# A change to a kernel

A Trainium2 kernel in raw Bass. Each change is traced through the code before it is run; then its result is given, and at the end why.

## The inputs

From the reference program:

~~~python
D_MODEL = 1024
BATCH = 1
SEQ = 256
DEPTH = 2
N_MIXERS = 3
GRID_W = 64
Q_BLOCK = 128
EPS = 1e-6
D_FF = 2816
FFN_RES = 0.5
DIFF_HEAD_DIM = 64
DIFF_HEADS = D_MODEL // (2 * DIFF_HEAD_DIM)
ROPE_THETA = 500000.0
ROPE_DIMS = DIFF_HEAD_DIM // 4
NA_HEAD_DIM = 64
NA_HEADS = D_MODEL // NA_HEAD_DIM
NA_WIN_H = 8
NA_WIN_W = 16
GQA_HEAD_DIM = 64
GQA_Q_HEADS = D_MODEL // GQA_HEAD_DIM
GQA_KV_HEADS = GQA_Q_HEADS // 4
AXIAL_THETA = 10000.0
N_A = len(range(0, DEPTH, N_MIXERS))
N_B = len(range(1, DEPTH, N_MIXERS))
N_C = len(range(2, DEPTH, N_MIXERS))
DEPTH_2 = 1
HEAD_DIM = 64
N_MOBA_HEADS = 8
N_FOX_HEADS = 8
MOBA_WIDTH = N_MOBA_HEADS * HEAD_DIM
FOX_WIDTH = N_FOX_HEADS * HEAD_DIM
MOBA_BLOCK = 256
MOBA_TOPK = 3
Q_CHUNK = 128
ROPE_DIM = HEAD_DIM // 4
D_FF_2 = 11 * D_MODEL // 4
CONV_WIDTH = 3
NORM_EPS = 1e-6
N_BRANCH = 2
NEG_INF = -1e30
IN_SPLITS = (MOBA_WIDTH, MOBA_WIDTH, MOBA_WIDTH, FOX_WIDTH, FOX_WIDTH, FOX_WIDTH, N_FOX_HEADS, N_BRANCH * D_MODEL)
def setup_inputs(seed=0):
    out = dict(first_inputs(seed))
    for name, value in second_inputs(seed + 1).items():
        if name != "x":
            out[name + "_2"] = value
    return out
def setup_inputs(seed=0):
    import zlib
    import numpy as np
    out = dict(_drawn_inputs(seed))
    spreads = {}
    factors = {'attn_norm_g_2': 8.0,
     'b_forget_2': 8.0,
     'b_gate_2': 5.538,
     'moba_q_norm_g_2': 8.0,
     'moba_k_norm_g_2': 8.0,
     'fox_q_norm_g_2': 8.0,
     'fox_k_norm_g_2': 8.0,
     'ffn_norm_g_2': 6.829,
     'ffn_conv_b_2': 8.0}
    for name, (base, spread) in spreads.items():
        noise = np.random.default_rng([zlib.crc32(name.encode()), seed]).standard_normal(out[name].shape)
        drawn = base * np.exp(spread * noise) if base else spread * noise
        out[name] = __import__('jax').numpy.asarray(drawn.astype(out[name].dtype))
    for name, factor in factors.items():
        out[name] = (out[name] * factor).astype(out[name].dtype)
    return out
~~~

## The kernel

This version passes the check below. Parts that the changes do not touch are left out, as marked.

~~~python
from contextlib import ExitStack
import concourse.bass as bass
from concourse import mybir
F32 = mybir.dt.float32
F32R = mybir.dt.float32r
ALU = mybir.AluOpType
ACT = mybir.ActivationFunctionType
AX_X = mybir.AxisListType.X
P = 128
S = 256
NT = S // P
D = 1024
KT = D // P
F = 2816
FC = 256
NCH = F // FC
FT = F // P
RING = 6
DMA2 = 32
UP = KT // 2
# ... lines 21 to 23 left out
GW = 64
GR = S // GW
NAH = 16
# ... lines 27 to 29 left out
SPLIT = (0, 1, 3, 4, 5, 7, 8, 11)
XB = [sum(8 if q in SPLIT else 4 for q in range(r)) for r in range(12)]
C_ID, C_ROPE, C_WIN, C_CAUS, C_TRI, C_FLIP, C_HEAD, C_END = 0, 128, 192, 256, 384, 896, 1024, 1032
B_ATTN, B_FFN, B_SUB, B_CONV, B_END = 0, 8, 16, 17, 17 + 4 * 22
def build(nc, x, norm_g, ffn1_wg, ffn1_wu, ffn1_wd, ffn2_wg, ffn2_wu, ffn2_wd, diff_w_in, diff_w_out,
# ... lines 35 to 39 left out
    with ctx:
# ... lines 41 to 45 left out
        whi = sb("whi", [P, RING, 2, 512], F32R)
        wlo = sb("wlo", [P, RING, 2, 512], F32R)
        h = sb("h", [P, NT, D])
        xhi = sb("xhi", [P, KT, S], F32R)
        xlo = sb("xlo", [P, KT, S], F32R)
        thi = sb("thi", [P, 2, S], F32R)
        tlo = sb("tlo", [P, 2, S], F32R)
# ... lines 53 to 57 left out
        sqa = sb("sqa", [P, D])
        aux = sb("aux", [P, 8192])
        gpost = sb("gpost", [P, D])
        ex = sb("ex", [P, 3, 2, S])
# ... lines 62 to 73 left out
        ssx = sb("ssx", [P, NT])
# ... lines 75 to 95 left out
        ident = cst[:, C_ID:C_ID + P]
# ... lines 97 to 107 left out
        nab = aux[:, :].rearrange("p (t h c) -> p t h c", t=NT, h=NAH)
        gates = aux[:, 0:4096].rearrange("p (t c) -> p t c", t=NT)
# ... lines 110 to 115 stand in the diff
        scratch = nc.dram_tensor("rpb_scratch", (240, 127), F32, kind="Internal").ap()
        s_dma = [sem(f"unit_landed{i}") for i in range(RING)]
        s_hi = sem("hi_done")
        s_lo = sem("lo_done")
        s_used = sem("unit_used")
# ... lines 121 to 124 left out
        s_yt = sem("y_bank_done")
# ... lines 126 to 131 left out
        s_src = sem("xt_source_ready")
        s_tr = sem("xt_transposed")
        s_xh = sem("xt_hi")
        s_xl = sem("xt_lo")
        s_ssx = sem("pre_norm_sum")
# ... lines 137 to 140 left out
        s_hth = sem("hidden_hi")
        s_htl = sem("hidden_lo")
# ... lines 143 to 198 left out
        def bank(b, t=0, w=2):
# ... lines 200 to 202 left out
        def slot(n0):
            return n0 % RING
        def load(sp, n0, it, dsts_srcs):
            s = slot(n0)
            sp.wait_ge(s_lo, n0 + 1 + RING * it)
            for dst, src in dsts_srcs(raw[:, s]):
                sp.dma_start(dst, src).then_inc(s_dma[s], 16)
        def hi(act, n0, it=0):
            if isinstance(it, int) and n0 + RING * it >= N_UNITS:
                return
            s = slot(n0)
            act.wait_ge(s_dma[s], DMA2 * (n0 // RING + 1) + DMA2 * it)
            act.wait_ge(s_used, n0 + 1 + RING * it)
            nc.scalar.copy(whi[:, s], raw[:, s]).then_inc(s_hi, 1)
        def lo(dve, n0, it=0):
            if isinstance(it, int) and n0 + RING * it >= N_UNITS:
                return
            s = slot(n0)
            dve.wait_ge(s_hi, n0 + 1 + RING * it)
            nc.vector.tensor_tensor(wlo[:, s], raw[:, s], whi[:, s].bitcast(F32), ALU.subtract).then_inc(s_lo, 1)
        def mm3(outs, ahi, alo, s, i, start, stop):
            last = None
            for t in range(NT):
# ... lines 226 to 228 left out
                last = nc.tensor.matmul(outs[t], alo[:, c], whi[:, s, i], start=False, stop=stop)
            return last
        def rounded_first(pe, r, ins, s):
            pe.wait_ge(s_xh, XB[r] + 1)
            for i, (k, outs, start) in enumerate(ins):
                for t in range(NT):
                    c = slice(t * P, (t + 1) * P)
                    nc.tensor.matmul(outs[t], xhi[:, k, c], whi[:, s, i], start=start, stop=False)
                    nc.tensor.matmul(outs[t], xhi[:, k, c], wlo[:, s, i], start=False, stop=False)
            pe.wait_ge(s_xl, XB[r] + 1)
            for i, (k, outs, start) in enumerate(ins):
# ... lines 240 to 285 stand in the diff
            for i in range(2):
                k = 2 * j + i
                last = mm3([ps[:, b] for b in banks], xhi[:, k], xlo[:, k], s, i, k == 0, k == KT - 1)
            last.then_inc(s_used, 1)
        def row_unit(pe, n0, it, ahi, alo, base, start, stop, between=None):
            s = slot(n0)
            pe.wait_ge(s_lo, RING + n0 + 1 + RING * it)
            for i in range(2):
                last = mm3([ps[:, base + i], ps[:, base + 2 + i]], ahi, alo, s, i, start, stop)
                if i == 0 and between is not None:
                    between()
            last.then_inc(s_used, 1)
        def last_rows(pe, n0, acts, base, ready=None):
            for u in range(2):
                pe.wait_ge(s_lo, RING + n0 + u + 1)
            for idx, u in ((0, 0), (1, 0), (0, 1), (1, 1), (2, 0), (2, 1), (3, 0), (3, 1)):
                t, i = idx // 2, idx % 2
                c = slice(t * P, (t + 1) * P)
                ahi, alo = acts[u]
                if idx == 0 and u == 1 and ready is not None:
                    pe.wait_ge(*ready)
# ... lines 307 to 309 left out
                last = nc.tensor.matmul(o, alo[:, c], whi[:, w, i], start=False, stop=u == 1)
                if idx == 3:
                    last.then_inc(s_used, 1)
                elif u == 1:
                    last.then_inc(s_yt, 1)
        def y_bank(eng, yt, last, idx):
            if idx < 3:
                eng.wait_ge(s_yt, 3 * (yt - 1) + idx + 1)
            else:
                eng.wait_ge(s_used, used(last))
        def keep_warm(pe, count, out_):
            for _ in range(count):
                nc.tensor.matmul(out_, ident, ident, start=True, stop=True)
        def xt_pe(pe, r, src, reverse=False, base=Z):
            if base == Y:
                pe.wait_ge(s_src, 4 * r)
            for t in range(NT):
                if t:
                    keep_warm(pe, 6, ps[:, base + 3, P:2 * P])
                for k in range(KT):
# ... lines 330 to 333 left out
                    ins = nc.tensor.matmul(o, a, flip, start=True, stop=True) if reverse else nc.tensor.transpose(o, a, ident)
                    if t == NT - 1 and k % 2 == 1:
                        ins.then_inc(s_tr, 1)
        def split_act(act, r, gain, t, b):
            act.wait_ge(s_tr, 4 * r + 2 * t + b + 1)
            for k in range(4):
                ins = nc.scalar.activation(xhi[:, 4 * b + k, t * P:(t + 1) * P], turned(t, 4 * b + k),
                                           ACT.Copy, scale=gain(4 * b + k))
                if k % 2:
                    ins.then_inc(s_xh, 1)
        def split_dve(dve, r, gain, t, b):
            for k in range(4):
                if k % 2 == 0:
                    dve.wait_ge(s_xh, XB[r] + 4 * t + 2 * b + k // 2 + 1)
                c = slice(t * P, (t + 1) * P)
                ins = nc.vector.scalar_tensor_tensor(
                    out=xlo[:, 4 * b + k, c], in0=turned(t, 4 * b + k), scalar=gain(4 * b + k),
                    in1=xhi[:, 4 * b + k, c].bitcast(F32), op0=ALU.mult, op1=ALU.subtract)
                if k % 2:
                    ins.then_inc(s_xl, 1)
        def xt_act(act, r, gain, late=None, base=Z):
            for b in range(4):
                act.wait_ge(s_tr, 4 * r + b + 1)
                if gain is None:
                    ins = nc.scalar.copy(xhi[:, 2 * b:2 * b + 2, :].rearrange("p k c -> p (k c)"), ps[:, base + b])
                else:
                    for i in range(2):
                        ins = nc.scalar.activation(xhi[:, 2 * b + i], ps[:, base + b, i * S:(i + 1) * S], ACT.Copy,
                                                   scale=gain(2 * b + i))
                ins.then_inc(s_xh, 1)
                if b == 1 and late is not None:
                    hi(act, late)
        def xt_dve(dve, r, gain, late=None, base=Z):
            for b in range(4):
                dve.wait_ge(s_xh, XB[r] + b + 1)
                if gain is None:
                    ins = nc.vector.tensor_tensor(xlo[:, 2 * b:2 * b + 2, :].rearrange("p k c -> p (k c)"), ps[:, base + b],
                                                  xhi[:, 2 * b:2 * b + 2, :].rearrange("p k c -> p (k c)").bitcast(F32),
                                                  ALU.subtract)
                else:
                    for i in range(2):
                        ins = nc.vector.scalar_tensor_tensor(
                            out=xlo[:, 2 * b + i], in0=ps[:, base + b, i * S:(i + 1) * S], scalar=gain(2 * b + i),
                            in1=xhi[:, 2 * b + i].bitcast(F32), op0=ALU.mult, op1=ALU.subtract)
                ins.then_inc(s_xl, 1)
                if b in (1, 3) and late is not None:
                    lo(dve, late - (b == 1))
        def gainA(layer, j):
            return lambda k: gA[:, (layer * 6 + j) * KT + k:(layer * 6 + j) * KT + k + 1]
        def gainB(c0):
# ... lines 384 to 393 stand in the diff
            def done(self, ins):
                ins.then_inc(self.s, 1)
                self.n += 1
                self.eng.wait_ge(self.s, self.n)
        def rstd(steps, out_, ss, n, factor=1.0):
            g = 1.0 / (factor * factor)
            w = out_.shape[-1]
            steps.done(nc.gpsimd.tensor_scalar(out_, ss, g / n, EPS * g, ALU.mult, ALU.add))
            return nc.gpsimd.tensor_tensor(out_, out_, nh[:, 0:w], ALU.pow)
# ... lines 403 to 423 stand in the diff
            pool.wait_ge(s_kz, 2 * m + 1)
            nc.gpsimd.memset(kT1[0:HD], 0.0).then_inc(s_kz, 1)
            pool.wait_ge(s_kz, 2 * m + 2)
        def post_pool(pool, steps, q, factor):
            for t in range(NT):
                pool.wait_ge(s_ssy, 4 * q + 2 * t + 2)
# ... lines 430 to 435 stand in the diff
                cols = [slice(0, 512), slice(512, 1024)]
# ... lines 437 to 458 stand in the diff
                        (dst[:, :, FC:2 * FC], wu.rearrange("(k p) f -> p k f", p=P)[:, 2 * j:2 * j + 2, bass.ds(c * FC, FC)])]
# ... lines 460 to 464 left out
        def ffn_sp(sp, n0, wg, wu, wd, gain=None, after=None):
# ... lines 466 to 474 left out
            if gain is not None:
                post_gain(sp, gain)
            for j in range(2):
                down_unit(sp, n0 + 64 + j, 0, wd, (NCH - 1) * FC + j * P)
# ... lines 479 to 485 stand in the diff
            turn(0)
            gate_up(pe, n0 + 4, 0, range(2, UP))
            def body(it, start):
                pe.wait_ge(s_htl, b + 2 * it + 2)
                if early and not start:
                    row_unit(pe, n0 + 8, it, thi[:, 0], tlo[:, 0], Y, start, False, lambda: turn(it + 1))
                else:
                    row_unit(pe, n0 + 8, it, thi[:, 0], tlo[:, 0], Y, start, False)
# ... lines 494 to 499 stand in the diff
            if early:
                keep_warm(pe, 6, ps[:, Z, 0:P])
            pe.wait_ge(s_htl, b + 2 * NCH - 1)
            last_rows(pe, n0 + 64, [(thi[:, j], tlo[:, j]) for j in range(2)], Y, (s_htl, b + 2 * NCH))
        def rows_used(eng, n0, c, j):
# ... lines 505 to 511 stand in the diff
                for j in range(2):
                    for t in range(NT):
# ... lines 514 to 522 stand in the diff
                    nc.scalar.activation(silu[:, t], ps[:, base + t, 0:FC], ACT.Silu, scale=rx[:, t:t + 1]).then_inc(s_si, 1)
# ... lines 524 to 536 stand in the diff
                for j in range(3):
                    hi(act, n0 + RING + 4 + j, it)
                swish(n0 + 7 + RING * it)
# ... lines 540 to 546 stand in the diff
            def gated(c, base=Z):
                for t in range(NT):
                    dve.wait_ge(s_si, 2 * b + 2 * c + t + 1)
                    nc.vector.scalar_tensor_tensor(out=hs[:, t], in0=ps[:, base + t, FC:2 * FC], scalar=rx[:, t:t + 1],
# ... lines 551 to 562 stand in the diff
                for j in range(3):
                    lo(dve, n0 + RING + 4 + j, it)
                gated(it + 1)
# ... lines 566 to 572 stand in the diff
                for j in range(UP):
# ... lines 574 to 586 left out
        def tops_act(act, n0, units=range(UP)):
            for j in units:
                hi(act, n0 + RING + j)
        def tops_dve(dve, n0, units=range(UP)):
            for j in units:
                lo(dve, n0 + RING + j)
        def evac_act(act, m, n0, e, r, order):
            act.wait_ge(s_used, used(n0 + UP * e + 3))
# ... lines 595 to 598 left out
        def evac_dve(dve, m, n0, e, r, order):
            dve.wait_ge(s_used, used(n0 + UP * e + 3))
            if e == 0:
# ... lines 602 to 609 stand in the diff
                    rounded_first(pe, r, [(0, [ps[:, base + i], ps[:, base + 2 + i]], True) for i in range(2)], slot(n0))
# ... lines 611 to 617 stand in the diff
        B2_ORDER = [0, 1, 3, 4, 2, 5]
        TASKS = [(p, t) for t in range(NT) for p in range(8)]
        NTASK = len(TASKS)
        NEX = 3
# ... lines 622 to 628 left out
        def qk_turn(pe, m, kind, which):
            for bk in range(4):
                if which == 1:
                    pe.wait_ge(s_qta, 4 * m + bk + 1)
                for p in (2 * bk, 2 * bk + 1):
                    c0 = qk_cols(kind, p)[which]
                    for t in range(NT):
                        o = ps[:, Y + bk, (p % 2) * S + t * P:(p % 2) * S + (t + 1) * P]
                        a = qkv[:, t, c0:c0 + P]
                        if kind == "na" and which == 0:
                            ins = nc.tensor.matmul(o, a, flip, start=True, stop=True)
                        else:
                            ins = nc.tensor.transpose(o, a, ident)
                ins.then_inc(s_qt, 1)
# ... lines 643 to 687 left out
            def turn(i):
                p, t = TASKS[i]
                if i == 0:
                    pe.wait_ge(s_qa, 6 * m + 6)
                    pe.wait_ge(s_qv, 6 * m + 6)
                    if kind == "b2":
                        pe.wait_ge(s_g, 8)
                if kind == "diff":
                    pe.wait_ge(s_a, b + i + 1)
                else:
                    pe.wait_ge(s_ex, 2 * (b + i + 1))
                if i >= 2:
                    pe.wait_ge(s_ate, b + i - 1)
                for c in range(1 if kind == "diff" else 2):
                    for st in range(keys(kind, t)):
                        ins = nc.tensor.transpose(ps[:, Z + 2 + i % 2, (2 * c + st) * P:(2 * c + st + 1) * P],
                                                  ex[:, i % NEX, c, st * P:(st + 1) * P], ident)
                ins.then_inc(s_at, 1)
# ... lines 706 to 762 left out
        def attn_dve(dve, steps, m, kind, between):
# ... lines 764 to 787 left out
            for i in range(NTASK + 1):
# ... lines 789 to 807 left out
                if i >= 1 and kind == "diff":
# ... lines 809 to 814 left out
                    nc.vector.scalar_tensor_tensor(out=ex[:, j % NEX, 0], in0=ex[:, j % NEX, 1], scalar=wgt[:, 1:2],
                                                   in1=ex[:, j % NEX, 0], op0=ALU.mult, op1=ALU.add).then_inc(s_a, 1)
# ... lines 817 to 828 left out
        def rope_dve(dve, steps, c0, groups):
            tmp = [qT[:, 0:4, :].rearrange("p k c -> p (k c)")[:, 0:groups * 16].rearrange("p (g c) -> p g c", c=16),
                   qT[:, 4:8, :].rearrange("p k c -> p (k c)")[:, 0:groups * 16].rearrange("p (g c) -> p g c", c=16)]
            for t in range(NT):
# ... lines 833 to 839 left out
                last = nc.vector.tensor_tensor(v[:, :, 0:16], tmp[0], tmp[1], ALU.add)
# ... lines 841 to 857 stand in the diff
                pe.wait_ge(s_ug, 2 * c + 2)
                for g in range(2):
                    for j in range(2):
                        for t in range(NT):
                            ins = nc.tensor.transpose(ps[:, Z + 2 + g, j * S + t * P:j * S + (t + 1) * P],
                                                      ug[:, t, g * FC + j * P:g * FC + (j + 1) * P], ident)
                ins.then_inc(s_ut, 1)
            ffn_pe_with(pe, 4, n0, 11, turn, early=True)
        def conv_ffn_act(act):
            n0 = n["f4"]
            def copy_up(last, base=Z):
                act.wait_ge(s_used, used(last))
                for t in range(NT):
                    nc.scalar.activation(ug[:, t], ps[:, base + t], ACT.Copy, scale=rx[:, t:t + 1]).then_inc(s_ug, 1)
# ... lines 872 to 880 left out
            def hidden(c, j):
                act.wait_ge(s_cc, 2 * c + j + 1)
                rows_used(act, n0, c, j)
                nc.scalar.copy(thi[:, j], cv2[:, j]).then_inc(s_hth, 1)
# ... lines 885 to 892 left out
            def body(it):
                for j in range(3):
                    hi(act, n0 + RING + 4 + j, it)
                copy_up(n0 + 7 + RING * it)
                hi(act, n0 + RING + 7, it)
                conv(it + 1)
                for j in range(2):
                    hidden(it + 1, j)
                    hi(act, n0 + RING + 8 + j, it)
            chunks(act, n0, body)
        def conv_ffn_dve(dve, steps):
# ... lines 904 to 921 left out
            def hidden(c, j):
                dve.wait_ge(s_hth, 2 * b + 2 * c + j + 1)
                nc.vector.tensor_tensor(tlo[:, j], cv2[:, j], thi[:, j].bitcast(F32), ALU.subtract).then_inc(s_htl, 1)
# ... lines 925 to 929 left out
            def body(it):
                for j in range(4):
                    lo(dve, n0 + RING + 4 + j, it)
                conv(it + 1)
                for j in range(2):
                    hidden(it + 1, j)
                    lo(dve, n0 + RING + 8 + j, it)
# ... lines 937 to 944 left out
        N_UNITS = at
# ... lines 946 to 950 left out
        def post_gain(sp, q):
# ... lines 952 to 954 left out
            sp.dma_start(gpost[:], norm_g[i, j:j + 1, :].broadcast_to([P, D])).then_inc(s_gp, 16)
        @block.sync
        def _(sp):
            sp.dma_start(cst[:, 0:P], const_pack[:, 0:P]).then_inc(s_cst, 16)
            sp.dma_start(h[:, 0, 0:512], x[0, 0:P, 0:512]).then_inc(s_x[0], 16)
# ... lines 960 to 966 stand in the diff
            post_gain(sp, 1)
            row_sp(sp, n["out0"], diff_w_out[0], D)
            ffn_sp(sp, n["f1"], *ffn_w[1], 2)
            ffn_sp(sp, n["f2"], *ffn_w[2], 3)
# ... lines 971 to 981 left out
            for idx in range(4):
                t, c = idx // 2, slice((idx % 2) * 512, (idx % 2 + 1) * 512)
                sp.wait_ge(s_src, FINAL_SRC - 3 + idx)
# ... lines 985 to 987 left out
        def _(pool):
            steps = Steps(pool, s_p)
            pool.dma_start(rowsB[B_ATTN:B_ATTN + 8], attn_norm_g_2.rearrange("a (k c) -> (a k) c", c=P)).then_inc(s_rowsB, 16)
            pool.dma_start(rowsB[B_FFN:B_FFN + 8], ffn_norm_g_2.rearrange("a (k c) -> (a k) c", c=P)).then_inc(s_rowsB, 16)
# ... lines 992 to 1004 left out
            for r in range(GR):
                t, half = r // 2, r % 2
                for kr in range(GR):
                    src = bass.AP(scratch.tensor, (7 - r + kr) * 127, [[1, GW], [15 * 127, NAH], [1, GW]])
# ... lines 1009 to 1028 left out
            for i in range(NAP):
                t, rows = i // (NAP // NT), NAH * GR * NT // NAP
                pool.wait_ge(s_used, used(n["f1"] + 3 * i))
# ... lines 1032 to 1041 left out
            pool.dma_start(bgate, b_gate_2.rearrange("a b c -> a (b c)").broadcast_to([P, 2 * D])).then_inc(s_aux2, 16)
# ... lines 1043 to 1055 left out
        def _(act):
            act.dma_start(rowsA, norm_g.rearrange("i j (k c) -> (i j k) c", c=P)).then_inc(s_rows, 16)
            act.wait_ge(s_gT, 1)
            nc.scalar.copy(gA[:], ps[:, Y + 2, 0:96]).then_inc(s_gev, 1)
# ... lines 1060 to 1080 stand in the diff
                    evac_act(act, m, n0, e, r, IN_ORDER)
                if m == 0:
# ... lines 1083 to 1087 left out
                def between(i):
                    if i == 2:
                        evac_act(act, m, n0, 5, r, IN_ORDER)
# ... lines 1091 to 1122 stand in the diff
                tops_act(act, n0 + UP * e)
                evac_act(act, 2, n0, e, 6, B2_ORDER)
            act.wait_ge(s_qa, 16)
            act.wait_ge(s_qv, 16)
            for k in range(4):
                if k == 3:
                    act.wait_ge(s_ss, 5)
                nc.scalar.activation(sq4[k], qkv[:, k // 2, (k % 2) * 1536:(k % 2) * 1536 + D],
                                     ACT.Square).then_inc(s_sq, 1)
# ... lines 1132 to 1141 left out
            nc.scalar.copy(cH, ps[:, Y, 0:S]).then_inc(s_fh, 1)
# ... lines 1143 to 1153 left out
            for g in (0, 1):
                nc.scalar.activation(gates[:, :, g * D:(g + 1) * D], gates[:, :, g * D:(g + 1) * D],
                                     ACT.Sigmoid).then_inc(s_sg, 1)
# ... lines 1157 to 1183 stand in the diff
            dve.wait_ge(s_cst2, 16)
            dve.wait_ge(s_rx, 1)
            ffn_dve(dve, 0, n["f0"])
            post_dve(dve, steps, 0, n["f0"] + 65, 1, gainA(0, 2))
# ... lines 1188 to 1211 left out
            steps.done(nc.vector.tensor_tensor(lam[:, 5:6], lam[:, 3:4], lam[:, 2:3], ALU.subtract))
            steps.done(nc.vector.tensor_scalar(lam[:, 4:5], lam[:, 5:6], -LAM_INIT, None, ALU.add))
            dve.wait_ge(s_gev, 2)
            nc.vector.tensor_scalar(gB[:, B_SUB:B_SUB + 1], gB[:, B_SUB:B_SUB + 1], 1.0 - LAM_INIT, None,
# ... lines 1216 to 1222 stand in the diff
            ffn_dve(dve, 1, n["f1"])
            post_dve(dve, steps, 2, n["f1"] + 65, 4, gainA(1, 0))
            dve.wait_ge(s_rx, 4)
            ffn_dve(dve, 2, n["f2"])
            post_dve(dve, steps, 3, n["f2"] + 65, 5, gainA(1, 2))
            between = qkv_dve(1, n["qkv1"], 4, False)
# ... lines 1229 to 1235 stand in the diff
            ffn_dve(dve, 3, n["f3"])
            post_dve(dve, steps, 5, n["f3"] + 65, 8, gainB(B_ATTN))
            n0, ng = n["qkv2"], n["gates"]
            nc.vector.tensor_copy(identr, ident).then_inc(s_idr, 1)
            nc.vector.tensor_copy(causr, caus).then_inc(s_idr, 1)
            dve.wait_ge(s_wfh, 1)
            nc.vector.tensor_tensor(wfx[:, :, 8:16], wf[:], wfx[:, :, 0:8].bitcast(F32), ALU.subtract).then_inc(s_wfl, 1)
# ... lines 1243 to 1255 left out
            def gate_logits(c):
                dve.wait_ge(s_used, used(ng + UP * c + 3))
# ... lines 1258 to 1296 left out
            nc.vector.tensor_tensor(cB[96:128], cH[96:128].bitcast(F32), ps[96:128, Y, 0:S], ALU.subtract).then_inc(s_fcv, 1)
# ... lines 1298 to 1312 left out
            dve.wait_ge(s_used, used(n["bra"] + 3))
# ... lines 1314 to 1318 left out
            for idx in range(4):
                t, c = idx // 2, slice((idx % 2) * 512, (idx % 2 + 1) * 512)
                y_bank(dve, 7, n["brb"] + 3, idx)
                if idx >= 2:
                    dve.wait_ge(s_src, 36 + idx - 1)
                steps.done(nc.vector.tensor_tensor(sqa[:, c], gates[:, t, D + (idx % 2) * 512:D + (idx % 2 + 1) * 512], ps[:, Y + idx], ALU.mult))
                nc.vector.tensor_tensor(osb[:, t, c], osb[:, t, c], sqa[:, c], ALU.add).then_inc(s_src, 1)
# ... lines 1326 to 1334 stand in the diff
            pe.sem_inc(s_used, RING)
            pe.wait_ge(s_cst, 16)
            keep_warm(pe, 5, ps[:, Y + 3, 0:P])
            pe.wait_ge(s_rows, 16)
            nc.tensor.transpose(ps[:, Y + 2, 0:96], rowsA, ident[0:96, 0:96]).then_inc(s_gT, 1)
# ... lines 1340 to 1346 stand in the diff
                    chunk_pe(pe, m, n0, e, range(UP))
                if kind == "diff":
# ... lines 1349 to 1357 left out
                    if i == 2:
                        chunk_pe(pe, m, n0, 5, range(3, UP))
# ... lines 1360 to 1372 stand in the diff
                    pe.wait_ge(s_qa, 17 + c)
                    pe.wait_ge(s_qv, 17 + c)
# ... lines 1375 to 1378 left out
            def forget_logits(t):
                c = slice(t * P, (t + 1) * P)
                o = ps[:, Y, t * 16:t * 16 + 16]
                for k in range(KT):
                    nc.tensor.matmul(o, xhi[:, k, c], wfx[:, k], start=k == 0, stop=False)
                    ins = nc.tensor.matmul(o, xlo[:, k, c], wfx[:, k], start=False, stop=k == KT - 1)
                ins.then_inc(s_fz, 1)
# ... lines 1386 to 1395 left out
            for t in range(NT):
                ins = nc.tensor.matmul(ps[:, Y, 0:S], lf4[:, t], tri[:, t], start=t == 0, stop=t == NT - 1)
            ins.then_inc(s_fc, 1)
# ... lines 1399 to 1410 left out
            xt_pe(pe, 9, o_sb, base=Y)
            proj_pe(pe, n["bra"], 9, 4, Z, 0, early=False)
# ... lines 1413 to 1419 stand in the diff
    c = np.zeros((P, C_END), np.float32)
    c[:, C_ID:C_ID + P] = np.eye(P, dtype=np.float32)
# ... lines 1422 to 1464 left out
~~~

## The check

Each version is built for the chip and then run in the instruction-level simulator with its race detector on. The run must end, and the outputs must be finite and agree with the reference within bounds. A version can fail by a data race, a semaphore race, a deadlock, NaN or inf, wrong values, a read of memory that it has not written, or a refusal by the build. The simulator fills memory that was never written with NaN and refuses most reads of bytes that still belong to an earlier tile.

## Change 1, to the kernel above

~~~diff
--- before.py
+++ after.py
@@ -110,6 +110,8 @@
         bgate = aux[:, 4096:6144]
         head_row = cst[:, C_HEAD:C_HEAD + 8]
         sq4 = [sqa[:]] + [qT[:, 4 * i:4 * i + 4, :].rearrange("p k c -> p (k c)") for i in range(2)] + [sqa[:]]
+        thiB, tloB = xhi[:, KT - 2:KT], xlo[:, KT - 2:KT]
+        junk = ex[:].rearrange("p a b c -> p (a b c)")[:, 0:D]
         pad = qT[0:120, :, :].rearrange("p k c -> p (k c)")[:, 0:254].rearrange("p (a c) -> p a c", a=2)
         ps = ctx.enter_context(nc.psum_tensor("ps", [P, 8, 512], F32))
         Y, Z = 0, 4
@@ -240,46 +242,67 @@
                 for t in range(NT):
                     last = nc.tensor.matmul(outs[t], xlo[:, k, t * P:(t + 1) * P], whi[:, s, i], start=False, stop=False)
             last.then_inc(s_used, 1)
-        def half_unit(pe, n0, r, j, t):
+        def rounded_part(pe, n0, r, j, t):
             s, c, o = slot(n0 + j), slice(t * P, (t + 1) * P), ps[:, Y + t]
             pe.wait_ge(s_hi, n0 + j + 1)
             pe.wait_ge(s_xh, XB[r] + 4 * t + j + 1)
             for i in range(2):
                 nc.tensor.matmul(o, xhi[:, 2 * j + i, c], whi[:, s, i], start=j == 0 and i == 0, stop=False)
+            pe.wait_ge(s_lo, RING + n0 + j + 1)
+            for i in range(2):
+                nc.tensor.matmul(o, xhi[:, 2 * j + i, c], wlo[:, s, i], start=False, stop=False)
+        def rest_part(pe, n0, r, j, t):
+            s, c, o = slot(n0 + j), slice(t * P, (t + 1) * P), ps[:, Y + t]
             pe.wait_ge(s_xl, XB[r] + 4 * t + j + 1)
             for i in range(2):
-                nc.tensor.matmul(o, xlo[:, 2 * j + i, c], whi[:, s, i], start=False, stop=False)
-            pe.wait_ge(s_lo, RING + n0 + j + 1)
-            for i in range(2):
-                last = nc.tensor.matmul(o, xhi[:, 2 * j + i, c], wlo[:, s, i], start=False, stop=j == UP - 1 and i == 1)
-            if t == NT - 1:
-                last.then_inc(s_used, 1)
+                last = nc.tensor.matmul(o, xlo[:, 2 * j + i, c], whi[:, s, i], start=False, stop=j == UP - 1 and i == 1)
+            return last
         def turned(t, k):
             return ps[:, Z + k // 2, (k % 2) * S + t * P:(k % 2) * S + (t + 1) * P]
-        def turn_half(pe, r, src, t, b):
+        def turn_half(pe, r, t, b):
             if r == 0:
                 pe.wait_ge(s_x[2 if t else b], 16)
             else:
                 pe.wait_ge(s_src, 4 * (r - 1) + 2 * t + b + 1)
             for k in range(4):
-                ins = nc.tensor.transpose(turned(t, 4 * b + k),
-                                          src[:, t, (4 * b + k) * P:(4 * b + k + 1) * P], ident)
+                ins = nc.tensor.transpose(turned(t, 4 * b + k), h[:, t, (4 * b + k) * P:(4 * b + k + 1) * P], ident)
             ins.then_inc(s_tr, 1)
         def first_chunk(pe, n0, r, mid=None):
-            turn_half(pe, r, h, 0, 0)
-            if r == 0:
-                keep_warm(pe, 8, ps[:, Y + 3, 0:P])
-            half_unit(pe, n0, r, 0, 0)
-            turn_half(pe, r, h, 0, 1)
-            half_unit(pe, n0, r, 1, 0)
-            half_unit(pe, n0, r, 2, 0)
-            turn_half(pe, r, h, 1, 0)
+            rounded_part(pe, n0, r, 0, 0)
+            turn_half(pe, r, 0, 1)
+            for j in range(1, UP):
+                rounded_part(pe, n0, r, j, 0)
+            turn_half(pe, r, 1, 0)
             if mid is not None:
                 mid()
-            half_unit(pe, n0, r, 3, 0)
-            turn_half(pe, r, h, 1, 1)
+            rest_part(pe, n0, r, 0, 0)
+            rest_part(pe, n0, r, 1, 0)
+            turn_half(pe, r, 1, 1)
+            rest_part(pe, n0, r, 2, 0)
+            rest_part(pe, n0, r, 3, 0)
             for j in range(UP):
-                half_unit(pe, n0, r, j, 1)
+                rounded_part(pe, n0, r, j, 1)
+                rest_part(pe, n0, r, j, 1).then_inc(s_used, 1)
+        def held_rows(pe, units, base, r):
+            for t in range(NT):
+                c = slice(t * P, (t + 1) * P)
+                for u, (n0, ahi, alo, ready) in enumerate(units):
+                    if t == 0:
+                        pe.wait_ge(s_lo, RING + n0 + 1)
+                        if ready is not None:
+                            pe.wait_ge(*ready)
+                    elif u == len(units) - 1:
+                        turn_half(pe, r, 0, 0)
+                    s, end = slot(n0), u == len(units) - 1
+                    for i in range(2):
+                        o = ps[:, base + 2 * t + i]
+                        nc.tensor.matmul(o, ahi[:, c], whi[:, s, i], start=False, stop=False)
+                        nc.tensor.matmul(o, ahi[:, c], wlo[:, s, i], start=False, stop=False)
+                        last = nc.tensor.matmul(o, alo[:, c], whi[:, s, i], start=False, stop=end)
+                        if end and (t == 0 or i == 0):
+                            last.then_inc(s_yt, 1)
+                    if t == 1:
+                        last.then_inc(s_used, 1)
         def col_unit(pe, n0, it, j, banks):
             s = slot(n0)
             pe.wait_ge(s_lo, RING + n0 + 1 + RING * it)
@@ -384,10 +407,9 @@
             return lambda k: gB[:, c0 + k:c0 + k + 1]
         def gain_sub(k):
             return gB[:, B_SUB:B_SUB + 1]
-        def pre_act(act, r):
-            for t in range(NT):
-                nc.scalar.activation(sqa[:], h[:, t], ACT.Square, accum_out=ssx[:, t:t + 1]).then_inc(s_ssx, 1)
-                act.wait_ge(s_ssx, 2 * r + t + 1)
+        def pre_act(act, r, t):
+            nc.scalar.activation(junk, h[:, t], ACT.Square, accum_out=ssx[:, t:t + 1]).then_inc(s_ssx, 1)
+            act.wait_ge(s_ssx, 2 * r + t + 1)
         class Steps:
             def __init__(self, eng, s):
                 self.eng, self.s, self.n = eng, s, 0
@@ -403,21 +425,26 @@
         def pre_pool(pool, steps, r):
             pool.wait_ge(s_ssx, 2 * r + 2)
             rstd(steps, rx[:], ssx[:], D).then_inc(s_rx, 1)
-        def post_act(act, q, yt, last, factor, r, gain):
+        def next_act(act, r, gain, q, last):
+            split_act(act, r, gain, 0, 1)
+            pre_act(act, q, 0)
+            for b in range(2):
+                split_act(act, r, gain, 1, b)
+            hi(act, last - 1 + RING)
+            pre_act(act, q, 1)
+            hi(act, last + RING)
+        def post_act(act, q, yt, last, factor, r, gain, nq):
             for idx in range(4):
                 t, i = idx // 2, idx % 2
-                if idx == 3:
+                if idx == 2:
+                    hi(act, last - 2 + RING)
                     split_act(act, r, gain, 0, 0)
                 y_bank(act, yt, last, idx)
                 if idx >= 2:
                     act.wait_ge(s_ssy, 4 * q + idx - 1)
                 nc.scalar.activation(sqa[:, i * 512:(i + 1) * 512], ps[:, Y + idx], ACT.Square,
                                      scale=D ** -0.5 / factor, accum_out=ssy[:, t, i:i + 1]).then_inc(s_ssy, 1)
-            split_act(act, r, gain, 0, 1)
-            hi(act, last - 1 + RING)
-            for b in range(2):
-                split_act(act, r, gain, 1, b)
-            hi(act, last + RING)
+            next_act(act, r, gain, nq, last)
         def zero_pool(pool, m, r):
             pool.wait_ge(s_rx, r + 1)
             nc.gpsimd.memset(kT[HD:P], 0.0).then_inc(s_kz, 1)
@@ -430,6 +457,12 @@
                 steps.done(nc.gpsimd.tensor_scalar(ry[:, t:t + 1], ssy[:, t, 0:1], ssy[:, t, 1:2], EPS / (factor * factor),
                                                    ALU.add, ALU.add))
                 nc.gpsimd.tensor_tensor(ry[:, t:t + 1], ry[:, t:t + 1], nh[:, 0:1], ALU.pow).then_inc(s_ry, 1)
+        def next_dve(dve, r, gain, last):
+            split_dve(dve, r, gain, 0, 1)
+            for b in range(2):
+                split_dve(dve, r, gain, 1, b)
+            for j in range(2):
+                lo(dve, last - 1 + j + RING)
         def post_dve(dve, steps, q, last, r, gain):
             dve.wait_ge(s_gp, 16 * (q + 1))
             for t in range(NT):
@@ -437,22 +470,18 @@
                 for i in range(2):
                     dve.wait_ge(s_ssy, 4 * q + 2 * t + i + 1)
                     steps.done(nc.vector.tensor_tensor(osb[:, t, cols[i]], ps[:, Y + 2 * t + i], gpost[:, cols[i]], ALU.mult))
-                if t:
-                    split_dve(dve, r, gain, 0, 1)
                 dve.wait_ge(s_ry, 2 * q + t + 1)
                 for i in range(2):
                     nc.vector.scalar_tensor_tensor(out=h[:, t, cols[i]], in0=osb[:, t, cols[i]], scalar=ry[:, t:t + 1],
                                                    in1=h[:, t, cols[i]], op0=ALU.mult, op1=ALU.add).then_inc(s_src, 1)
-                split_dve(dve, r, gain, t, 0)
-            split_dve(dve, r, gain, 1, 1)
-            for j in range(2):
-                lo(dve, last - 1 + j + RING)
+                if t == 0:
+                    lo(dve, last - 2 + RING)
+                    split_dve(dve, r, gain, 0, 0)
+            next_dve(dve, r, gain, last)
         def chunks(eng, n0, body):
-            more = n0 + 66 < N_UNITS
-            with eng.Fori(0, NCH - 1 if more else NCH - 2) as it:
+            with eng.Fori(0, NCH - 2) as it:
                 body(it)
-            if not more:
-                body(NCH - 2)
+            body(NCH - 2)
         def gu_unit(sp, n0, it, j, c, wg, wu):
             def parts(dst):
                 return [(dst[:, :, 0:FC], wg.rearrange("(k p) f -> p k f", p=P)[:, 2 * j:2 * j + 2, bass.ds(c * FC, FC)]),
@@ -479,7 +508,7 @@
         def gate_up(pe, n0, it, units=range(UP)):
             for j in units:
                 col_unit(pe, n0 + j, it, j, [Z, Z + 1])
-        def ffn_pe_with(pe, f, n0, r, turn, early=False, mid=None):
+        def ffn_pe_with(pe, f, n0, r, turn, early=False, nr=None, mid=None):
             b = 2 * NCH * f
             first_chunk(pe, n0, r, mid)
             gate_up(pe, n0 + 4, 0, range(2))
@@ -494,6 +523,17 @@
                     turn(it + 1)
                 row_unit(pe, n0 + 9, it, thi[:, 1], tlo[:, 1], Y, False, False)
             body(0, True)
+            if not early:
+                with pe.Fori(1, NCH - 2) as it:
+                    gate_up(pe, n0 + 4, it)
+                    body(it, False)
+                gate_up(pe, n0 + 4, NCH - 2)
+                pe.wait_ge(s_htl, b + 2 * NCH - 2)
+                row_unit(pe, n0 + 8, NCH - 2, thi[:, 0], tlo[:, 0], Y, False, False)
+                turn(NCH - 1)
+                held_rows(pe, [(n0 + 63, thi[:, 1], tlo[:, 1], None)] +
+                          [(n0 + 64 + j, thiB[:, j], tloB[:, j], (s_htl, b + 2 * NCH - 1 + j)) for j in range(2)], Y, nr)
+                return
             with pe.Fori(1, NCH - 1) as it:
                 gate_up(pe, n0 + 4, it)
                 body(it, False)
@@ -505,7 +545,7 @@
             if isinstance(c, int) and c == 0:
                 return
             eng.wait_ge(s_used, used(n0 + 8 + j) - RING + RING * c)
-        def ffn_pe(pe, f, n0, r, mid=None):
+        def ffn_pe(pe, f, n0, r, nr, mid=None):
             b = NCH * f
             def hidden_t(c):
                 pe.wait_ge(s_hc, 2 * b + 2 * c + 2)
@@ -514,9 +554,10 @@
                         ins = nc.tensor.transpose(ps[:, Z + 2 + j, t * P:(t + 1) * P],
                                                   hs[:, t, j * P:(j + 1) * P], ident)
                 ins.then_inc(s_ht, 1)
-            ffn_pe_with(pe, f, n0, r, hidden_t, mid=mid)
+            ffn_pe_with(pe, f, n0, r, hidden_t, nr=nr, mid=mid)
         def ffn_act(act, f, n0, r):
             b = NCH * f
+            LAST = NCH - 1
             def swish(last, base=Z):
                 act.wait_ge(s_used, used(last))
                 for t in range(NT):
@@ -524,13 +565,16 @@
             def hidden(c, j):
                 if j == 0:
                     act.wait_ge(s_ht, b + c + 1)
+                if isinstance(c, int) and c == LAST:
+                    nc.scalar.copy(thiB[:, j], ps[:, Z + 2 + j, 0:S]).then_inc(s_hth, 1)
+                    return
                 rows_used(act, n0, c, j)
                 nc.scalar.copy(thi[:, j], ps[:, Z + 2 + j, 0:S]).then_inc(s_hth, 1)
-            for j in range(3):
-                hi(act, n0 + RING + j)
+            hi(act, n0 + RING)
             act.wait_ge(s_rx, r + 1)
             swish(n0 + 3, Y)
-            hi(act, n0 + RING + 3)
+            for j in range(1, UP):
+                hi(act, n0 + RING + j)
             hidden(0, 0)
             hidden(0, 1)
             def body(it):
@@ -540,7 +584,8 @@
                 hi(act, n0 + RING + 7, it)
                 for j in range(2):
                     hidden(it + 1, j)
-                    hi(act, n0 + RING + 8 + j, it)
+                    if j == 0 or not isinstance(it, int):
+                        hi(act, n0 + RING + 8 + j, it)
             chunks(act, n0, body)
         def ffn_dve(dve, f, n0):
             b = NCH * f
@@ -551,12 +596,16 @@
                                                    in1=silu[:, t], op0=ALU.mult, op1=ALU.mult).then_inc(s_hc, 1)
             def hidden(c, j):
                 dve.wait_ge(s_hth, 2 * b + 2 * c + j + 1)
+                if isinstance(c, int) and c == NCH - 1:
+                    nc.vector.tensor_tensor(tloB[:, j], ps[:, Z + 2 + j, 0:S], thiB[:, j].bitcast(F32),
+                                            ALU.subtract).then_inc(s_htl, 1)
+                    return
                 nc.vector.tensor_tensor(tlo[:, j], ps[:, Z + 2 + j, 0:S], thi[:, j].bitcast(F32),
                                         ALU.subtract).then_inc(s_htl, 1)
-            for j in range(3):
+            lo(dve, n0 + RING)
+            gated(0, Y)
+            for j in range(1, UP):
                 lo(dve, n0 + RING + j)
-            gated(0, Y)
-            lo(dve, n0 + RING + 3)
             hidden(0, 0)
             hidden(0, 1)
             def body(it):
@@ -566,7 +615,8 @@
                 lo(dve, n0 + RING + 7, it)
                 for j in range(2):
                     hidden(it + 1, j)
-                    lo(dve, n0 + RING + 8 + j, it)
+                    if j == 0 or not isinstance(it, int):
+                        lo(dve, n0 + RING + 8 + j, it)
             chunks(dve, n0, body)
         def chunk_sp(sp, n0, w, cols):
             for c, c0 in enumerate(cols):
@@ -602,8 +652,9 @@
                 dve.wait_ge(s_rx, r + 1)
             nc.vector.tensor_scalar(qkv[:, 1, order[e] * 512:(order[e] + 1) * 512], ps[:, chunk_bank(e) + 1],
                                     rx[:, 1:2], None, ALU.mult).then_inc(s_qv, 1)
-        def proj_pe(pe, n0, r, kts, base, first=0, early=True):
-            plain = kts - 2 if early else kts
+        def proj_pe(pe, n0, r, kts, base, first=0, early=True, nr=None):
+            held = 0 if not early else 2 if nr in (None, 11) else 3
+            plain = kts - held
             for j in range(plain):
                 if first + j == 0:
                     pe.wait_ge(s_lo, RING + n0 + 1)
@@ -611,7 +662,9 @@
                     continue
                 pe.wait_ge(s_xl, XB[r] + (first + j) // 2 + 1)
                 row_unit(pe, n0 + j, 0, xhi[:, first + j], xlo[:, first + j], base, j == 0, j == kts - 1)
-            if early:
+            if nr is not None:
+                held_rows(pe, [(n0 + j, xhi[:, j], xlo[:, j], (s_xl, XB[r] + j // 2 + 1)) for j in range(plain, kts)], base, nr)
+            elif early:
                 pe.wait_ge(s_xl, XB[r] + (first + kts - 1) // 2 + 1)
                 last_rows(pe, n0 + plain, [(xhi[:, first + j], xlo[:, first + j]) for j in (plain, plain + 1)], base)
         IN_ORDER = [0, 1, 2, 3, 4, 5]
@@ -841,17 +894,11 @@
                 if t == 0:
                     steps.done(last)
             last.then_inc(s_qr, 1)
-        def add_dve(dve, yt, last, split=lambda t, b: None):
+        def add_dve(dve, yt, last):
             for idx in range(4):
-                if idx == 2:
-                    split(0, 0)
-                if idx == 3:
-                    split(0, 1)
                 c = slice((idx % 2) * 512, (idx % 2 + 1) * 512)
                 y_bank(dve, yt, last, idx)
                 nc.vector.tensor_tensor(h[:, idx // 2, c], h[:, idx // 2, c], ps[:, Y + idx], ALU.add).then_inc(s_src, 1)
-            for b in range(2):
-                split(1, b)
         def conv_ffn_pe(pe):
             n0 = n["f4"]
             def turn(c):
@@ -960,7 +1007,7 @@
             def load_x(j):
                 if j == 0:
                     sp.dma_start(h[:, 0, 512:D], x[0, 0:P, 512:D]).then_inc(s_x[1], 16)
-                if j == 2:
+                if j == 3:
                     sp.dma_start(h[:, 1], x[0, P:S, :]).then_inc(s_x[2], 16)
             ffn_sp(sp, n["f0"], *ffn_w[0], 0, load_x)
             chunk_sp(sp, n["qkv0"], diff_w_in[0], [512 * c for c in range(6)])
@@ -1060,21 +1107,22 @@
             act.wait_ge(s_gev, 1)
             split_act(act, 0, gainA(0, 0), 0, 0)
             hi(act, 0)
+            hi(act, 1)
             split_act(act, 0, gainA(0, 0), 0, 1)
-            hi(act, 1)
             hi(act, 2)
+            hi(act, 3)
             split_act(act, 0, gainA(0, 0), 1, 0)
-            hi(act, 3)
             split_act(act, 0, gainA(0, 0), 1, 1)
             act.wait_ge(s_gT, 2)
             nc.scalar.copy(gB[:], ps[:, Y + 2, P:P + B_END]).then_inc(s_gev, 1)
             for s in s_x:
                 act.wait_ge(s, 16)
-            pre_act(act, 0)
-            for i in range(4, RING):
-                hi(act, i)
+            hi(act, 4)
+            for t in range(NT):
+                pre_act(act, 0, t)
+            hi(act, 5)
             ffn_act(act, 0, n["f0"], 0)
-            post_act(act, 0, 1, n["f0"] + 65, 0.5, 1, gainA(0, 2))
+            post_act(act, 0, 1, n["f0"] + 65, 0.5, 1, gainA(0, 2), 1)
             def qkv_act(m, n0, r):
                 for e in range(5):
                     tops_act(act, n0 + UP * e)
@@ -1091,32 +1139,26 @@
                     if i == 4:
                         tops_act(act, n0 + UP * 5, range(3, UP))
                 return between
-            pre_act(act, 1)
             act.wait_ge(s_lsum, 1)
             nc.scalar.activation(lam[:, 2:4], lam[:, 0:2], ACT.Exp).then_inc(s_lexp, 1)
             attn_act(act, 0, "diff", qkv_act(0, n["qkv0"], 1))
             act.wait_ge(s_sub, 1)
             xt_act(act, 2, gain_sub)
-            for j in range(6):
+            for j in range(5):
                 hi(act, n["out0"] + RING + j)
-            post_act(act, 1, 2, n["out0"] + 7, 1.0, 3, gainA(0, 4))
-            pre_act(act, 2)
+            post_act(act, 1, 2, n["out0"] + 7, 1.0, 3, gainA(0, 4), 2)
             ffn_act(act, 1, n["f1"], 2)
-            post_act(act, 2, 3, n["f1"] + 65, 0.5, 4, gainA(1, 0))
-            pre_act(act, 3)
+            post_act(act, 2, 3, n["f1"] + 65, 0.5, 4, gainA(1, 0), 3)
             ffn_act(act, 2, n["f2"], 3)
-            post_act(act, 3, 4, n["f2"] + 65, 0.5, 5, gainA(1, 2))
-            pre_act(act, 4)
+            post_act(act, 3, 4, n["f2"] + 65, 0.5, 5, gainA(1, 2), 4)
             attn_act(act, 1, "na", qkv_act(1, n["qkv1"], 4))
             xt_act(act, 6, None)
-            for j in range(6):
+            for j in range(5):
                 hi(act, n["out1"] + RING + j)
-            post_act(act, 4, 5, n["out1"] + 7, 1.0, 7, gainA(1, 4))
-            pre_act(act, 5)
+            post_act(act, 4, 5, n["out1"] + 7, 1.0, 7, gainA(1, 4), 5)
             ffn_act(act, 3, n["f3"], 5)
-            post_act(act, 5, 6, n["f3"] + 65, 0.5, 8, gainB(B_ATTN))
+            post_act(act, 5, 6, n["f3"] + 65, 0.5, 8, gainB(B_ATTN), 6)
             n0, ng = n["qkv2"], n["gates"]
-            pre_act(act, 6)
             act.wait_ge(s_wf, 16)
             nc.scalar.copy(wfx[:, :, 0:8], wf[:]).then_inc(s_wfh, 1)
             for e in range(4):
@@ -1157,27 +1199,24 @@
             for j in range(7):
                 hi(act, n["bra"] + RING + j)
             xt_act(act, 10, None, n["brb"] + RING + 3)
-            for j in range(7):
+            for j in range(6):
                 hi(act, n["out2"] + RING + j)
-            for t in range(NT):
-                for b in range(2):
-                    split_act(act, 11, gainB(B_FFN), t, b)
-            hi(act, n["out2"] + RING + 7)
-            pre_act(act, 7)
+            split_act(act, 11, gainB(B_FFN), 0, 0)
+            next_act(act, 11, gainB(B_FFN), 7, n["out2"] + 7)
             conv_ffn_act(act)
         @block.vector
         def _(dve):
             steps = Steps(dve, s_v)
             dve.sem_inc(s_lo, RING)
             dve.wait_ge(s_gev, 1)
+            lo(dve, 0)
             split_dve(dve, 0, gainA(0, 0), 0, 0)
-            lo(dve, 0)
+            lo(dve, 1)
             split_dve(dve, 0, gainA(0, 0), 0, 1)
-            lo(dve, 1)
             lo(dve, 2)
-            split_dve(dve, 0, gainA(0, 0), 1, 0)
             lo(dve, 3)
-            split_dve(dve, 0, gainA(0, 0), 1, 1)
+            for b in range(2):
+                split_dve(dve, 0, gainA(0, 0), 1, b)
             for i in range(4, RING):
                 lo(dve, i)
             dve.wait_ge(s_cst, 16)
@@ -1216,7 +1255,7 @@
                                     ALU.mult).then_inc(s_sub, 1)
             attn_dve(dve, steps, 0, "diff", qkv_dve(0, n["qkv0"], 1, True))
             xt_dve(dve, 2, gain_sub)
-            for j in range(6):
+            for j in range(5):
                 lo(dve, n["out0"] + RING + j)
             post_dve(dve, steps, 1, n["out0"] + 7, 3, gainA(0, 4))
             dve.wait_ge(s_rx, 3)
@@ -1229,7 +1268,7 @@
             dve.wait_ge(s_nar, NAP)
             attn_dve(dve, steps, 1, "na", between)
             xt_dve(dve, 6, None)
-            for j in range(6):
+            for j in range(5):
                 lo(dve, n["out1"] + RING + j)
             post_dve(dve, steps, 4, n["out1"] + 7, 7, gainA(1, 4))
             dve.wait_ge(s_rx, 6)
@@ -1326,9 +1365,9 @@
             xt_dve(dve, 10, None, n["brb"] + RING + 3)
             for j in range(6):
                 lo(dve, n["out2"] + RING + j)
-            add_dve(dve, 8, n["out2"] + 7, lambda t, b: split_dve(dve, 11, gainB(B_FFN), t, b))
-            for j in (6, 7):
-                lo(dve, n["out2"] + RING + j)
+            add_dve(dve, 8, n["out2"] + 7)
+            split_dve(dve, 11, gainB(B_FFN), 0, 0)
+            next_dve(dve, 11, gainB(B_FFN), n["out2"] + 7)
             conv_ffn_dve(dve, steps)
         @block.tensor
         def _(pe):
@@ -1340,7 +1379,9 @@
             def turn_rows():
                 pe.wait_ge(s_rowsB, 80)
                 nc.tensor.transpose(ps[:, Y + 2, P:P + B_END], rowsB, ident[0:B_END, 0:B_END]).then_inc(s_gT, 1)
-            ffn_pe(pe, 0, n["f0"], 0, turn_rows)
+            turn_half(pe, 0, 0, 0)
+            keep_warm(pe, 8, ps[:, Y + 3, 0:P])
+            ffn_pe(pe, 0, n["f0"], 0, 1, turn_rows)
             def qkv_pe(m, n0, r, kind):
                 first_chunk(pe, n0, r)
                 for e in range(1, 5):
@@ -1360,13 +1401,13 @@
                 return between
             attn_pe(pe, 0, "diff", qkv_pe(0, n["qkv0"], 1, "diff"))
             xt_pe(pe, 2, o_sb)
-            proj_pe(pe, n["out0"], 2, 8, Y)
-            ffn_pe(pe, 1, n["f1"], 3)
-            ffn_pe(pe, 2, n["f2"], 4)
+            proj_pe(pe, n["out0"], 2, 8, Y, nr=3)
+            ffn_pe(pe, 1, n["f1"], 3, 4)
+            ffn_pe(pe, 2, n["f2"], 4, 5)
             attn_pe(pe, 1, "na", qkv_pe(1, n["qkv1"], 5, "na"))
             xt_pe(pe, 6, o_sb, reverse=True)
-            proj_pe(pe, n["out1"], 6, 8, Y)
-            ffn_pe(pe, 3, n["f3"], 7)
+            proj_pe(pe, n["out1"], 6, 8, Y, nr=7)
+            ffn_pe(pe, 3, n["f3"], 7, 8)
             n0, ng = n["qkv2"], n["gates"]
             def gate_pe(c, units):
                 if c < 2:
@@ -1413,7 +1454,7 @@
             pe.wait_ge(s_xl, XB[9] + 4)
             proj_pe(pe, n["brb"], 9, 4, Y, 4)
             xt_pe(pe, 10, osb)
-            proj_pe(pe, n["out2"], 10, 8, Y)
+            proj_pe(pe, n["out2"], 10, 8, Y, nr=11)
             conv_ffn_pe(pe)
 def constants():
     import numpy as np
~~~

### Trace

1. Hunks in order.
 - `thiB, tloB` name xhi/xlo rows 6-7. `junk` names the first 1024 floats of `ex` (1536 in all).
 - `half_unit` becomes `rounded_part` (waits s_hi, s_xh, s_lo) and `rest_part` (waits s_xl).
 - `first_chunk` is reordered, and `turn_half(0,0)` moves into the new `held_rows` (s_yt, s_used, banks Y..Y+3).
 - `pre_act` takes t and writes `junk`. `next_act` and `next_dve` are new; `post_act` and `post_dve` reorder splits and unit conversions.
 - `chunks` always peels the last trip. `ffn_pe_with` peels one more trip and uses thiB/tloB for chunk 10.
 - `proj_pe` holds 3 units, or 2 for nr=11. `add_dve` loses its splits.
 - The x load of tile 1 moves to j==3. The ACT, DVE and PE streams are adapted.

2. Conversions around an FFN boundary, n0 relative, last = n0+65. In the last body (it = 9), `hi(act, n0 + RING + 8 + j, it)` with j=0 is unit n0+68; j=1 (n0+69) is skipped. `post_act` at idx 2 does `hi(last - 2 + RING)` = n0+69, then `next_act` does n0+70 and n0+71. No unit is lost or doubled. For out0, five conversions reach out0+10, then out0+11, +12, +13. For out2, six reach out2+11, then +12 and +13. All counts close.

3. Can `held_rows` deadlock? At t=0 the last unit posts s_yt for i=0 and 1. At t=1, units 0 and 1 post s_used, then `turn_half(pe, r, 0, 0)` waits `s_src` 4(r-1)+1. That increment needs the DVE's t=0 part of `post_dve`, which needs s_yt 1-2, s_ssy and s_ry. None depends on the held t=1 matmuls. `hi(last-2+RING)` needs only unit 0's s_used, already posted. Then s_yt's third increment comes at t=1, i=0, and s_used at i=1, matching `y_bank` idx 2 and 3. No cycle.

4. Does thiB overwrite live xhi? ACT's hidden(10) waits `s_ht` b+11, posted after the final `gate_up` on the in-order PE, so rows 6-7 are dead. For the next norm, `split_act(0,0)` writes rows 0-3 only. `split_act(0,1)` writes rows 4-7 but waits s_tr 4r+2, posted after `held_rows`. Ordered. The out projections hold rows 5-7 (6-7 for out2), also disjoint from rows 0-3.

5. `pre_act(q,0)` reads h[:,0] after s_tr 4r+2, which follows both t=0 s_src increments. `pre_act(q,1)` follows s_tr 4r+4. The values 2q+t+1 stay consecutive. `junk` is 1024 of 1536 floats; ACT reaches it after attention's output has been transposed and projected. Aliases of `ex` in omitted lines cannot be judged.

6. Bank Z reuse by `turn_half(0,0)` inside `held_rows`. After an FFN, Z and Z+1 held gate/up and were read before s_hc; the PE waited on s_hc in `hidden_t`. After a projection, `ready` demands s_xl XB[r]+4, so xt_dve has finished with Z..Z+3. `turn_half(0,1)` writes Z+2, Z+3 after all of the previous s_htl. These are safe.

7. The second-tile turns share banks with the first tile: `turned(t, k)` is bank Z + k//2, columns (k%2)*256 + t*128. So t=1, b=1 writes Z+2 and Z+3, which `split_dve(0,1)` reads through `in0=turned(t, 4 * b + k)`. Formerly `half_unit(3,0)` stood before `turn_half(1,1)` and waited s_xl XB[r]+4, so the DVE was done. What protects it now? Between them stand `rest_part(0,0)` and `rest_part(1,0)`, waiting s_xl XB[r]+1 and +2. Each split posts two increments, so +2 proves only `split_dve(0,0)`. `rest_part(2,0)`, with +3, comes after the turn.

8. Could s_lo close it? `rounded_part(3,0)` waits s_lo for next unit 3. With next0 = last+1, that is last+4 = last-2+RING. On the DVE, `lo(dve, last - 2 + RING)` runs in `post_dve` at t==0, before even `split_dve(0,0)`. It proves nothing about `split_dve(0,1)`. At r=0, by contrast, the order is lo 0, split(0,0), lo 1, split(0,1), lo 2, lo 3, so the same wait covers both splits. The first norm is safe.

9. Could s_src close it? `turn_half(1,1)` waits s_src 4(r-1)+4, which is the final h update. `next_dve`, with `split_dve(0,1)`, begins after that update. The increment precedes the reads instead of following them. s_xh XB[r]+4 in `rounded_part(3,0)` covers ACT's reads only. So at r=1 the PE's transposes into Z+2/Z+3, columns 128-255 and 384-511, have no order against DVE reads of columns 0-127 and 256-383 in the same banks, all partitions. The bytes are disjoint, but the Trainium skill's PSUM page says a TensorE write and a VectorE access on the same bank and quadrant collide even at disjoint columns.

10. Is `turn_half(1,0)` (banks Z, Z+1) affected too? In `post_dve`, `split_dve(0,0)` precedes the t=1 s_src increments on the same strict-FIFO queue, so s_src +3 covers it. At r=11, `add_dve` posts all four s_src before `split_dve(0,0)`, and lo of unit 3 is also earlier. There even Z and Z+1 are unprotected. This is a second, later instance.

11. Is the overlap reachable in time? After s_src's fourth increment the DVE runs four small reads. The PE, released for tile 1 by the third, has four transposes and four matmuls before its turn. The spans are close, and no wait separates them. The neighbouring code separates engines by bank throughout: `if k % 2 == 0: dve.wait_ge(s_xh, ...)` steps the DVE one bank behind ACT.

12. Y banks: `rounded_part(0,0)` writes Y after s_xh XB[r]+1, which descends from h updates made after both osb products read Y and Y+1. Tile 1 writes Y+1 later still. No fault here.

13. Ranking: waits, counts and values all close, and no deadlock appears. The first unordered pair is at r=1, the PE's `turn_half(1,1)` against the DVE's `split_dve(0,1)` in Z+2/Z+3, repeated at later norms and wider at r=11. The data would be right if the accesses never met, so the expected report is a PSUM bank race. The remaining doubt is whether the detector judges by bank here.

Verdict before the run: it fails with a data race (chance of passing: 27 in 100).

### Result

The version failed with a data race.

~~~text
PsumBankConflict: PSUM bank conflict (core 0): PE WRITE(ps) and the earlier DVE READ(ps) both use PSUM bank 6, partitions 0-31, and nothing orders them: the earlier instruction is DVE instruction #144 and engine PE is only synchronized with DVE instructions through #142.
Prior Instruction I-3003 : DVE TensorScalarPtr out=[dt.float32r@xlo_set+1280:[[2048, 128], [1, 128]]] in=[dt.float32@ps_set+3328:[[4096, 128], [1, 128]], dt.float32@gA_set+21:[[96, 128], [1, 1]], dt.float32@xhi_set+1280:[[2048, 128], [1, 128]]] op0=AluOpType.mult reverse0=False op1=AluOpType.subtract reverse1=False apply_transpose=False is_tensor_scalar_addr=False is_scalar_tensor_tensor=True is_tensor_tensor_scan=False negate_second_output=False  update:S[xt_lo]++1
Current Instruction I-4995 :  PE Matmult wait:S[xt_source_ready]>=4 out=[dt.float32@ps_set+3200:[[4096, 128], [1, 128]]] in=[dt.float32@cst_set:[[1032, 128], [1, 128]], dt.float32@h_set+1536:[[2048, 128], [1, 128]]] start_tensor_calc=True stop_tensor_calc=True is_transpose=True tile_size=(128, 128) tile_position=(0, 0) 
~~~

## Trying a fix

Steps 7 and 9 found it: ps+3328 is the read of k=5 in `split_dve(0,1)` at r=1, ps+3200 the PE's k=4 transpose in `turn_half(1,1)`, both bank 6. `s_src` reaches DVE #142, not #144. Step 10's gap at r=11 needs mending too.

~~~diff
--- before.py
+++ after.py
@@ -265,4 +265,6 @@
             else:
                 pe.wait_ge(s_src, 4 * (r - 1) + 2 * t + b + 1)
+            if t:
+                pe.wait_ge(s_xl, XB[r] + 2 * b + 2)
             for k in range(4):
                 ins = nc.tensor.transpose(turned(t, 4 * b + k), h[:, t, (4 * b + k) * P:(4 * b + k + 1) * P], ident)
~~~

The turns of tile 1 now wait for the tile 0 splits that read their banks: XB[r]+2 for Z and Z+1, XB[r]+4 for Z+2 and Z+3. ACT's later reads inherit that order through `s_tr`. Those splits need only tile 0 turns and `held_rows`, both issued earlier, so no cycle is seen and no count changes. The remaining risk is a fault hidden behind the first one, chiefly an alias of `ex` in left-out lines. Chance of passing: 80 in 100.

The patched version passed the check.

The run confirms that the two waits together pass; the patched version was not run on a chip. The patch cures the fault and gives up the overlap of `turn_half(1,1)` with `split_dve(0,1)` in the norms after the first. The b=0 wait adds an order only at r=11, since `s_lo` at r=0 and `s_src` at the other norms already give it. The b=0 wait was not tested alone. "need only tile 0 turns and `held_rows`" is false: `split_dve(0,0)` in `post_dve` also follows `lo(dve, last - 2 + RING)`, which needs ACT's `s_hi`.

## Why change 1 failed

The Trainium skill's PSUM page gives the rule: two engines must not meet in one bank and 32-partition quadrant, even at disjoint columns. Before the change, `half_unit(1,0)` and `half_unit(3,0)` carried the `s_xl` waits ahead of the two tile 1 turns. The page measures wrong reads and error 1004 when a TensorE write meets a VectorE read, so a chip is exposed whenever they overlap in time.

The trace in hindsight. The forecast was right. Steps 7 to 9 decided it and hold: the `s_xl` wait was lost, and `s_lo`, `s_src` and `s_xh` do not replace it. Step 11, on how close the two spans are, was a guess; step 5 left aliases of `ex` in omitted lines open. Step 3 is wrong that `hi(last-2+RING)` needs only unit 0's `s_used`: `hi` also waits on `s_dma` for the unit's load, which makes no cycle.

The result settles the doubt in step 13: the checker does judge by bank. The second instance, in step 10, was not reported, since the run stopped at r=1. In the patched version the b=0 wait orders that pair.

To carry over. When matmul work is reordered around a transpose that reuses a PSUM bank, list the waits that the moved matmuls carried. For each other engine that uses the same bank and quadrant, check that the remaining waits order its last access before the transpose, even if the columns differ. The order may be indirect, through the increment of a later compute instruction on that engine's in-order queue (a trailing nop's does not signal completion) or through a chain of waits.
